# Deferring the scatter-add of expert blocks by one more trip in the MoE loop, with a longer chain of row-index registers in SBUF

A Trainium2 kernel in raw Bass, reviewed for correctness before it was run.

## The reference

~~~python
import math
import jax, jax.numpy as jnp
from jax import lax
import numpy as np
D_MODEL = 1024
BATCH = 1
SEQ = 1024
DEPTH = 1
CHUNK = 64
QBLOCK = 128
EPS = 1e-6
DN_HEADS = 4
DN_DK = 128
DN_DV = 128
CONV_K = 4
SA_HEADS = 4
SA_DQK = 128
SA_DV = 128
KV_RANK = 256
IDX_HEADS = 4
IDX_DIM = 64
IDX_TOPK_MAX = 256
SM_SCALE = SA_DQK ** -0.5
IDX_W_SCALE = (IDX_HEADS * IDX_DIM) ** -0.5
N_EXPERTS = 64
TOP_K = 8
N_GROUPS = 8
TOPK_GROUPS = 4
D_EXPERT = 256
D_SHARED = 256
ROUTED_SCALE = 2.5
MOE_BLOCK = 128
DN_QK = DN_HEADS * DN_DK
DN_V = DN_HEADS * DN_DV
CONV_DIM = 2 * DN_QK + DN_V
SA_Q = SA_HEADS * SA_DQK
IDX_Q = IDX_HEADS * IDX_DIM
IN_SIZES = (DN_QK, DN_QK, DN_V, DN_V, DN_HEADS, DN_HEADS, SA_Q, KV_RANK, IDX_Q, IDX_DIM, IDX_HEADS)
D_IN = 2 * DN_QK + 2 * DN_V + 2 * DN_HEADS + SA_Q + KV_RANK + IDX_Q + IDX_DIM + IDX_HEADS
MIX_WIDTH = DN_V + SA_HEADS * SA_DV
kernel_name = "hybrid_deltanet_dsa_moe_adaln_block"
def rms_norm(x, g):
    x32 = x.astype(jnp.float32)
    y = x32 * lax.rsqrt(jnp.mean(x32 * x32, axis=-1, keepdims=True) + EPS)
    return (y * g.astype(jnp.float32)).astype(x.dtype)
def layer_norm(x, g, b):
    x32 = x.astype(jnp.float32)
    mu = jnp.mean(x32, axis=-1, keepdims=True)
    xc = x32 - mu
    y = xc * lax.rsqrt(jnp.mean(xc * xc, axis=-1, keepdims=True) + EPS)
    return (y * g.astype(jnp.float32) + b.astype(jnp.float32)).astype(x.dtype)
def l2_normalize(x):
    x32 = x.astype(jnp.float32)
    return (x32 * lax.rsqrt(jnp.sum(x32 * x32, axis=-1, keepdims=True) + EPS)).astype(x.dtype)
def split_cols(a, sizes):
    offsets = []
    acc = 0
    for s in sizes[:-1]:
        acc += s
        offsets.append(acc)
    return jnp.split(a, offsets, axis=-1)
def causal_depthwise_conv(x, w):
    ch = x.shape[-1]
    return lax.conv_general_dilated(
        x, w[:, None, :].astype(x.dtype), window_strides=(1,),
        padding=[(w.shape[0] - 1, 0)], dimension_numbers=("NWC", "WIO", "NWC"),
        feature_group_count=ch)
def gated_delta_rule(q, k, v, g, beta):
    B, T, H, DK = q.shape
    DV = v.shape[-1]
    n = T // CHUNK
    f32 = jnp.float32
    def blk(a):
        a = a.astype(f32).reshape(B, n, CHUNK, H, *a.shape[3:])
        return jnp.swapaxes(a, 2, 3)
    q, k, v, g, beta = blk(q), blk(k), blk(v), blk(g), blk(beta)
    g = jnp.cumsum(g, axis=-1)
    pos = jnp.arange(CHUNK)
    causal = pos[:, None] >= pos[None, :]
    strict = pos[:, None] > pos[None, :]
    decay = jnp.exp(jnp.where(causal, g[..., :, None] - g[..., None, :], -jnp.inf))
    kb = k * beta[..., None]
    a_strict = jnp.where(strict, jnp.einsum("bnhid,bnhjd->bnhij", kb, k) * decay, 0.0)
    lhs = a_strict + jnp.eye(CHUNK, dtype=f32)
    rhs = jnp.concatenate([v * beta[..., None], kb * jnp.exp(g)[..., None]], axis=-1)
    sol = lax.linalg.triangular_solve(lhs, rhs, left_side=True, lower=True)
    u, w = sol[..., :DV], sol[..., DV:]
    qk = jnp.einsum("bnhid,bnhjd->bnhij", q, k) * decay
    q_dec = q * jnp.exp(g)[..., None]
    k_dec = k * jnp.exp(g[..., -1:] - g)[..., None]
    g_tot = jnp.exp(g[..., -1])
    def step(S, inp):
        q_c, qk_c, u_c, w_c, k_c, gt = inp
        v_new = u_c - jnp.einsum("bhcd,bhde->bhce", w_c, S)
        o = jnp.einsum("bhcd,bhde->bhce", q_c, S) + jnp.einsum("bhij,bhje->bhie", qk_c, v_new)
        S = S * gt[..., None, None] + jnp.einsum("bhcd,bhce->bhde", k_c, v_new)
        return S, o
    S0 = jnp.zeros((B, H, DK, DV), f32)
    xs = tuple(jnp.moveaxis(a, 1, 0) for a in (q_dec, qk, u, w, k_dec, g_tot))
    _, o = lax.scan(step, S0, xs)
    return jnp.swapaxes(jnp.moveaxis(o, 0, 1), 2, 3).reshape(B, T, H, DV)
def sparse_attention(q_lat, ckv, q_ix, k_ix, w_ix, topk):
    B, T, H, R = q_lat.shape
    nb = T // QBLOCK
    key_pos = jnp.arange(T)
    def to_blocks(a):
        return jnp.moveaxis(a.reshape(B, nb, QBLOCK, *a.shape[2:]), 1, 0)
    def attend_block(args):
        ql, qi, wi, start = args
        t = start + jnp.arange(QBLOCK)
        limit = (t // CHUNK + 1) * CHUNK
        admissible = key_pos[None, :] < limit[:, None]
        rel = jax.nn.relu(jnp.einsum("bqhd,bsd->bqhs", qi, k_ix))
        score = jnp.einsum("bqh,bqhs->bqs", wi, rel).astype(jnp.float32)
        score = jnp.where(admissible[None], score, -jnp.inf)
        _, idx = lax.top_k(score, topk)
        valid = idx < limit[None, :, None]
        kv = jax.vmap(lambda a, i: a[i])(ckv, idx)
        logits = jnp.einsum("bqhr,bqkr->bqhk", ql, kv).astype(jnp.float32) * SM_SCALE
        logits = jnp.where(valid[:, :, None, :], logits, -jnp.inf)
        p = jax.nn.softmax(logits, axis=-1).astype(kv.dtype)
        return jnp.einsum("bqhk,bqkr->bqhr", p, kv)
    starts = jnp.arange(nb) * QBLOCK
    out = lax.map(attend_block, (to_blocks(q_lat), to_blocks(q_ix), to_blocks(w_ix), starts))
    return jnp.moveaxis(out, 0, 1).reshape(B, T, H, R)
def token_mixers(h, w_in, conv_w, a_log, dt_bias, dn_norm_g, kv_norm_g, w_uk, w_uv,
                 idx_k_ln_g, idx_k_ln_b, topk):
    B, T, _ = h.shape
    proj = h @ w_in
    (q_dn, k_dn, v_dn, z_dn, b_dn, a_dn, q_sa, ckv, q_ix, k_ix, w_ix) = split_cols(proj, IN_SIZES)
    qkv = jax.nn.silu(causal_depthwise_conv(jnp.concatenate([q_dn, k_dn, v_dn], axis=-1), conv_w))
    q_dn, k_dn, v_dn = jnp.split(qkv, [DN_QK, 2 * DN_QK], axis=-1)
    q_dn = l2_normalize(q_dn.reshape(B, T, DN_HEADS, DN_DK)) * (DN_DK ** -0.5)
    k_dn = l2_normalize(k_dn.reshape(B, T, DN_HEADS, DN_DK))
    v_dn = v_dn.reshape(B, T, DN_HEADS, DN_DV)
    beta = jax.nn.sigmoid(b_dn.astype(jnp.float32))
    g = -jnp.exp(a_log.astype(jnp.float32)) * jax.nn.softplus(
        a_dn.astype(jnp.float32) + dt_bias.astype(jnp.float32))
    o_dn = gated_delta_rule(q_dn, k_dn, v_dn, g, beta).astype(h.dtype)
    o_dn = rms_norm(o_dn, dn_norm_g) * jax.nn.silu(z_dn.reshape(B, T, DN_HEADS, DN_DV))
    q_sa = q_sa.reshape(B, T, SA_HEADS, SA_DQK)
    ckv = rms_norm(ckv, kv_norm_g)
    q_lat = jnp.einsum("bthd,hrd->bthr", q_sa, w_uk)
    q_ix = q_ix.reshape(B, T, IDX_HEADS, IDX_DIM)
    k_ix = layer_norm(k_ix, idx_k_ln_g, idx_k_ln_b)
    w_ix = w_ix * IDX_W_SCALE
    o_lat = sparse_attention(q_lat, ckv, q_ix, k_ix, w_ix, topk)
    o_sa = jnp.einsum("bthr,hrd->bthd", o_lat, w_uv)
    return jnp.concatenate([o_dn.reshape(B, T, DN_V), o_sa.reshape(B, T, SA_HEADS * SA_DV)], axis=-1)
def moe_ffn(h, router_w, router_b, w_gate, w_up, w_down, s_gate, s_up, s_down):
    B, T, D = h.shape
    xt = h.reshape(-1, D)
    n_tok = xt.shape[0]
    scores = jax.nn.sigmoid((xt @ router_w).astype(jnp.float32))
    choice = scores + router_b.astype(jnp.float32)
    grouped = choice.reshape(n_tok, N_GROUPS, N_EXPERTS // N_GROUPS)
    group_score = jnp.sum(lax.top_k(grouped, 2)[0], axis=-1)
    _, top_groups = lax.top_k(group_score, TOPK_GROUPS)
    group_mask = jnp.any(top_groups[..., None] == jnp.arange(N_GROUPS), axis=1)
    expert_mask = jnp.repeat(group_mask, N_EXPERTS // N_GROUPS, axis=1)
    _, top_e = lax.top_k(jnp.where(expert_mask, choice, -jnp.inf), TOP_K)
    gate = jnp.take_along_axis(scores, top_e, axis=1)
    gate = gate / jnp.sum(gate, axis=-1, keepdims=True) * ROUTED_SCALE
    n_assign = n_tok * TOP_K
    flat_e = top_e.reshape(-1)
    order = jnp.argsort(flat_e)
    sorted_e = flat_e[order]
    sorted_tok = (order // TOP_K).astype(jnp.int32)
    sorted_gate = gate.reshape(-1)[order]
    counts = jnp.bincount(flat_e, length=N_EXPERTS)
    padded = (counts + MOE_BLOCK - 1) // MOE_BLOCK * MOE_BLOCK
    starts = jnp.cumsum(counts) - counts
    pad_ends = jnp.cumsum(padded)
    pad_starts = pad_ends - padded
    dest = pad_starts[sorted_e] + jnp.arange(n_assign) - starts[sorted_e]
    cap = n_assign + N_EXPERTS * MOE_BLOCK
    n_blocks = cap // MOE_BLOCK
    buf_tok = jnp.full((cap,), n_tok, jnp.int32).at[dest].set(sorted_tok)
    buf_gate = jnp.zeros((cap,), jnp.float32).at[dest].set(sorted_gate)
    blk_e = jnp.minimum(jnp.searchsorted(pad_ends, jnp.arange(n_blocks) * MOE_BLOCK, side="right"),
                        N_EXPERTS - 1)
    def expert_block(args):
        tok, gt, e = args
        xb = jnp.take(xt, tok, axis=0, mode="fill", fill_value=0)
        hb = jax.nn.silu(xb @ w_gate[e]) * (xb @ w_up[e])
        return (hb @ w_down[e]) * gt[:, None].astype(xb.dtype)
    y = lax.map(expert_block, (buf_tok.reshape(n_blocks, MOE_BLOCK),
                               buf_gate.reshape(n_blocks, MOE_BLOCK), blk_e))
    routed = jax.ops.segment_sum(y.reshape(cap, D), buf_tok, num_segments=n_tok)
    shared = (jax.nn.silu(xt @ s_gate) * (xt @ s_up)) @ s_down
    return (routed + shared).reshape(B, T, D)
def setup_inputs(seed: int = 0) -> dict:
    key = jax.random.key(seed)
    ks = jax.random.split(key, 32)
    f32 = jnp.float32
    L = DEPTH
    def nrm(k, shape, fan_in):
        return jax.random.normal(k, shape, f32) * (fan_in ** -0.5)
    def gain(k, shape):
        return 1.0 + 0.02 * jax.random.normal(k, shape, f32)
    x = jax.random.normal(ks[0], (BATCH, SEQ, D_MODEL), f32)
    c = jax.random.normal(ks[1], (BATCH, D_MODEL), f32)
    ada_w = 0.02 * jax.random.normal(ks[2], (L, D_MODEL, 6 * D_MODEL), f32)
    ada_b = 0.02 * jax.random.normal(ks[3], (L, 6 * D_MODEL), f32)
    norm1_g = gain(ks[4], (L, D_MODEL))
    w_in = nrm(ks[5], (L, D_MODEL, D_IN), D_MODEL)
    conv_w = nrm(ks[6], (L, CONV_K, CONV_DIM), CONV_K)
    a_log = jnp.log(jax.random.uniform(ks[7], (L, DN_HEADS), f32, 1.0, 16.0))
    dt = jnp.exp(jax.random.uniform(ks[8], (L, DN_HEADS), f32, math.log(1e-3), math.log(1e-1)))
    dt_bias = dt + jnp.log(-jnp.expm1(-dt))
    dn_norm_g = gain(ks[9], (L, DN_DV))
    kv_norm_g = gain(ks[10], (L, KV_RANK))
    w_uk = nrm(ks[11], (L, SA_HEADS, KV_RANK, SA_DQK), KV_RANK)
    w_uv = nrm(ks[12], (L, SA_HEADS, KV_RANK, SA_DV), KV_RANK)
    idx_k_ln_g = gain(ks[13], (L, IDX_DIM))
    idx_k_ln_b = 0.02 * jax.random.normal(ks[14], (L, IDX_DIM), f32)
    w_out = nrm(ks[15], (L, MIX_WIDTH, D_MODEL), MIX_WIDTH)
    norm2_g = gain(ks[16], (L, D_MODEL))
    router_w = nrm(ks[17], (L, D_MODEL, N_EXPERTS), D_MODEL)
    router_b = 0.01 * jax.random.normal(ks[18], (L, N_EXPERTS), f32)
    exp_w_gate = nrm(ks[19], (L, N_EXPERTS, D_MODEL, D_EXPERT), D_MODEL)
    exp_w_up = nrm(ks[20], (L, N_EXPERTS, D_MODEL, D_EXPERT), D_MODEL)
    exp_w_down = nrm(ks[21], (L, N_EXPERTS, D_EXPERT, D_MODEL), D_EXPERT)
    sh_w_gate = nrm(ks[22], (L, D_MODEL, D_SHARED), D_MODEL)
    sh_w_up = nrm(ks[23], (L, D_MODEL, D_SHARED), D_MODEL)
    sh_w_down = nrm(ks[24], (L, D_SHARED, D_MODEL), D_SHARED)
    final_g = gain(ks[25], (D_MODEL,))
    return {"x": x, "c": c, "ada_w": ada_w, "ada_b": ada_b, "norm1_g": norm1_g, "w_in": w_in,
            "conv_w": conv_w, "a_log": a_log, "dt_bias": dt_bias, "dn_norm_g": dn_norm_g,
            "kv_norm_g": kv_norm_g, "w_uk": w_uk, "w_uv": w_uv, "idx_k_ln_g": idx_k_ln_g,
            "idx_k_ln_b": idx_k_ln_b, "w_out": w_out, "norm2_g": norm2_g, "router_w": router_w,
            "router_b": router_b, "exp_w_gate": exp_w_gate, "exp_w_up": exp_w_up,
            "exp_w_down": exp_w_down, "sh_w_gate": sh_w_gate, "sh_w_up": sh_w_up,
            "sh_w_down": sh_w_down, "final_g": final_g}
def reference(x, c, ada_w, ada_b, norm1_g, w_in, conv_w, a_log, dt_bias, dn_norm_g, kv_norm_g,
              w_uk, w_uv, idx_k_ln_g, idx_k_ln_b, w_out, norm2_g, router_w, router_b,
              exp_w_gate, exp_w_up, exp_w_down, sh_w_gate, sh_w_up, sh_w_down, final_g):
    T = x.shape[1]
    topk = min(IDX_TOPK_MAX, T // 4)
    cond = jax.nn.silu(c)
    for l in range(DEPTH):
        mod = (cond @ ada_w[l] + ada_b[l])[:, None, :]
        sh1, sc1, gt1, sh2, sc2, gt2 = jnp.split(mod, 6, axis=-1)
        h = rms_norm(x, norm1_g[l]) * (1 + sc1) + sh1
        mix = token_mixers(h, w_in[l], conv_w[l], a_log[l], dt_bias[l], dn_norm_g[l], kv_norm_g[l],
                           w_uk[l], w_uv[l], idx_k_ln_g[l], idx_k_ln_b[l], topk)
        x = x + gt1 * (mix @ w_out[l])
        h = rms_norm(x, norm2_g[l]) * (1 + sc2) + sh2
        x = x + gt2 * moe_ffn(h, router_w[l], router_b[l], exp_w_gate[l], exp_w_up[l], exp_w_down[l],
                              sh_w_gate[l], sh_w_up[l], sh_w_down[l])
    return rms_norm(x, final_g)
_drawn_inputs = setup_inputs
def setup_inputs(seed=0):
    import zlib
    import numpy as np
    out = dict(_drawn_inputs(seed))
    spreads = {}
    factors = {'dn_norm_g': 2.858,
     'kv_norm_g': 4.052,
     'idx_k_ln_g': 4.206,
     'idx_k_ln_b': 5.072,
     'final_g': 2.802}
    for name, (base, spread) in spreads.items():
        noise = np.random.default_rng([zlib.crc32(name.encode()), seed]).standard_normal(out[name].shape)
        drawn = base * np.exp(spread * noise) if base else spread * noise
        out[name] = __import__('jax').numpy.asarray(drawn.astype(out[name].dtype))
    for name, factor in factors.items():
        out[name] = (out[name] * factor).astype(out[name].dtype)
    return out
~~~

## The kernel before

This version passed the check below.

Parts that the change does not touch are left out, as marked.

~~~python
from contextlib import ExitStack
import concourse.bass as bass
import numpy as np
from concourse import mybir
F32, I32, U32 = mybir.dt.float32, mybir.dt.int32, mybir.dt.uint32
ALU, ACT = mybir.AluOpType, mybir.ActivationFunctionType
AX = mybir.AxisListType
P = 128
D, T = 1024, 1024
NT, NK = T // P, D // P
HALF = 512
EPS = 1e-6
H, DH = 4, 128
CONV_K, CHUNK = 4, 64
KV_R, IX_H, IX_D, TOPK = 256, 4, 64, 256
SM_SCALE, IX_SCALE = DH ** -0.5, (IX_H * IX_D) ** -0.5
NE, NG, TOP_G, TOP_E, FE = 64, 8, 4, 8, 256
ROUTED = 2.5
CAP = T // P
NEG, TAKEN, TAKEN_CUT = -1e30, -3e38, -2e38
C_Q, C_K, C_V, C_Z, C_BA, C_QSA, C_CKV, C_QIX, C_KIX = 0, 512, 1024, 1536, 2048, 2056, 2568, 2824, 3080
AUX = KV_R + IX_D + IX_H + 2 * H
V_ADAB, V_N1, V_N2, V_C, V_KVG, V_KG, V_KB, V_DG, V_ROWS = 0, 48, 56, 64, 72, 74, 75, 76, 77
SEL_TILES = range(TOPK // P, NT)
ROUNDS = TOPK // 8
# ... lines 26 to 36 left out
def build(nc, x, c, ada_w, ada_b, norm1_g, w_in, conv_w, a_log, dt_bias, dn_norm_g, kv_norm_g, w_uk, w_uv,
# ... lines 38 to 40 left out
    with ctx:
        def sb(name, shape, dt=F32):
            return ctx.enter_context(nc.sbuf_tensor(name, shape, dt))
        def sem(name):
            return ctx.enter_context(nc.semaphore(name))
        xn_dram = nc.dram_tensor("xn_tokens", (T + P, D), F32).ap()
        acc_dram = nc.dram_tensor("moe_sum", (T + P, D), F32).ap()
        table_dram = nc.dram_tensor("dispatch", (P * NE * CAP, 2), I32).ap()
        arena = sb("arena", [P, 193 * 256])
        KB = 256
# ... lines 51 to 53 left out
        R_QKV, R_QSA, R_KV, R_Z, R_SC, R_PAN = 32, 80, 96, 128, 144, 161
# ... lines 55 to 82 left out
        CT = at(R_SC, 5 * HALF).rearrange("p (l n) -> p l n", l=5)
        X, XT, P1 = at(R_SC + 10, HALF), at(R_SC + 12, HALF), at(R_SC + 14, HALF)
        wT = at(30, HALF)
        R_DM = R_KV
# ... lines 87 to 100 left out
        sg, hm, hmT, upb = (at(92 + i, FE) for i in range(4))
        tbl = at(128, NE * CAP * 2).bitcast(I32)
        condrep = at(132, NK * P).rearrange("p (k n) -> p k n", k=NK)
        ytmp = [at(136 + 2 * i, HALF) for i in range(2)]
# ... lines 105 to 108 left out
        x3 = at(0, NT * D).rearrange("p (t d) -> p t d", t=NT)
        ident = sb("ident", [P, P])
        ones = sb("ones", [P, P])
        tri = sb("tri", [P, P])
        after = sb("after", [P, P])
        before = sb("before", [P, P])
        half = sb("half", [P, 2, P])
        vecs = sb("vecs", [V_ROWS, P])
        cwr = sb("cwr", [48, P])
        vT = sb("vT", [P, V_ROWS + 48])
        cond = sb("cond", [P, NK])
        A1, B1, A2, B2 = (sb(n, [P, NK]) for n in ("A1", "B1", "A2", "B2"))
        epsc = sb("epsc", [P, 4])
        st = sb("st", [P, 4, NT * H * 2])
        gates = sb("gates", [P, 10, NT * H])
        rowc = sb("rowc", [P, 2 * H])
        pre = [sb(f"pre{i}", [P, HALF + 3]) for i in range(2)]
        ints = sb("ints", [1, 2 * NE + 1], I32)
        m8 = sb("m8", [P, 8])
        lowm = sb("lowm", [P, NG, NG])
        rb = sb("rb", [P, NE])
        erow = sb("erow", [P, NE])
        pay = pre[0][:, 0:128].bitcast(I32)
        d8 = pre[0][:, 128:192]
        di = [pre[0][:, 192 + 64 * i:256 + 64 * i].bitcast(I32) for i in range(2)]
        dest_i = pre[0][:, 320:384].bitcast(I32)
        gsm = pre[1][:, 0:128].rearrange("p (a n) -> p a n", a=2)
        cni = pre[1][:, 128:192].bitcast(I32)
        nbf = pre[1][:, 192:256]
        nbc = pre[1][0:NE, 256:384]
        idx_now, idx_prev, idx_zero = (sb(n, [P, 1], I32) for n in ("idx_now", "idx_prev", "idx_zero"))
        psum = ctx.enter_context(nc.psum_tensor("psum", [P, 8 * HALF], F32))
        def bank(b, n=1):
            return psum[:, b * HALF:(b + n) * HALF]
        def heads(ap):
            return ap.rearrange("p (h n) -> p h n", h=H)
        def per_head(col):
            return col.unsqueeze(2).to_broadcast([P, H, DH])
        def each_head(mask):
            return mask.unsqueeze(1).to_broadcast([P, H, P])
        w_in_k = w_in.rearrange("o (k p) n -> p (o k) n", p=P)
        ada_k = ada_w.rearrange("o (k p) n -> p (o k) n", p=P)
        w_out_k = w_out.rearrange("o (k p) n -> p (o k) n", p=P)
        rw_k = router_w.rearrange("o (k p) n -> p (o k) n", p=P)
        sg_k = sh_w_gate.rearrange("o (k p) n -> p (o k) n", p=P)
        su_k = sh_w_up.rearrange("o (k p) n -> p (o k) n", p=P)
        sd_k = sh_w_down.rearrange("o (k p) n -> p (o k) n", p=P)
        PANELS = [(f"ada{i}", HALF, [(ada_k, i * HALF, HALF, 0)]) for i in (0, 1, 2, 3)]
        PANELS += [("aux", AUX, [(w_in_k, C_CKV, KV_R, 0), (w_in_k, C_KIX, IX_D + IX_H, KV_R),
# ... lines 158 to 166 left out
        NBUF = len(panel)
        PAN = {n: i for i, (n, _, _) in enumerate(PANELS)}
# ... lines 169 to 177 left out
        GROUPS = [("hT", k, hf, "act" if k % 2 else "dve") for hf in range(2) for k in range(NK)]
# ... lines 179 to 187 left out
        GIDX = {g[:3]: i for i, g in enumerate(GROUPS)}
# ... lines 189 to 192 left out
        RING = 4
# ... lines 194 to 238 left out
        TILE = lambda t: slice(t * P, (t + 1) * P)
        HSL = lambda h: slice(h * DH, (h + 1) * DH)
# ... lines 241 to 247 left out
        def sa_evac(act, t):
            act.wait_ge(s_oT_full, t + 1)
            act.activation(qsaT[:, :, TILE(t)], heads(bank(3)), ACT.Copy).then_inc(s_sa_ready, 1)
        @block.sync
        def _(sp):
# ... lines 253 to 262 left out
            for i, (name, cols, parts) in enumerate(PANELS):
# ... lines 264 to 281 left out
                for src, c0, n, o in parts:
                    sp.dma_start(pan(name)[:, :, o:o + n], src[:, :, c0:c0 + n]).then_inc(pan_in[i % NBUF], 16)
            for t in range(NT):
                sp.wait_ge(s_xh2_ready, t + 1)
                sp.dma_start(xn_dram[TILE(t), :], xh2[:, t, :]).then_inc(s_xn_out, 16)
            sp.wait_ge(s_xn_out, 16 * NT)
            sp.wait_ge(s_h2_act, NT)
# ... lines 289 to 292 left out
            def load_expert(e, i):
                gu = wslot[i][:, 0:4096].rearrange("p (k n) -> p k n", k=NK)
                dn_w = wslot[i][:, 4096:6144].rearrange("p (k n) -> p k n", k=2)
                arrived = s_w_in0 if i == 0 else s_w_in1
                sp.dma_start(gu[:, :, 0:FE], gate_k[bass.ds(e, 1)].rearrange("a p k n -> (a p) k n")).then_inc(arrived, 16)
                sp.dma_start(gu[:, :, FE:HALF], up_k[bass.ds(e, 1)].rearrange("a p k n -> (a p) k n")).then_inc(arrived, 16)
                sp.dma_start(dn_w, down_k[bass.ds(e, 1)].rearrange("a p k n -> (a p) k n")).then_inc(arrived, 16)
            for i in range(2):
                load_expert(i, i)
# ... lines 302 to 305 left out
            for t in range(NT):
                sp.wait_ge(s_o_ready, t + 1)
                sp.dma_start(out[0, TILE(t), :], xg if t % 2 == 0 else xTm).then_inc(out_done[t % 2], 16)
            for done in out_done:
                sp.wait_ge(done, 8 * NT)
        @block.gpsimd
        def _(pool):
# ... lines 313 to 317 left out
            pool.affine_select(out=ident[:, :], in_=ident[:, :], compare_op=ALU.not_equal, fill=1.0, base=0,
                               pattern=[[-1, P]], channel_multiplier=1).then_inc(consts_ready, 1)
            pool.affine_select(out=before[:, :], in_=ones[:, :], compare_op=ALU.is_gt, fill=0.0, base=0,
                               pattern=[[1, P]], channel_multiplier=-1).then_inc(consts_ready, 1)
            pool.affine_select(out=after[:, :], in_=ones[:, :], compare_op=ALU.is_gt, fill=0.0, base=0,
                               pattern=[[-1, P]], channel_multiplier=1).then_inc(consts_ready, 1)
            pool.affine_select(out=tri[:, :], in_=ones[:, :], compare_op=ALU.is_ge, fill=0.0, base=0,
                               pattern=[[1, P]], channel_multiplier=-1).then_inc(consts_ready, 1)
            pool.memset(epsc[:, 0:1], EPS).then_inc(consts_ready, 1)
            pool.memset(epsc[:, 1:2], 1.0).then_inc(consts_ready, 1)
            for p in pre:
                pool.memset(p[:, 0:3], 0.0).then_inc(consts_ready, 1)
# ... lines 330 to 336 left out
            pool.wait_ge(s_sa_ready, NT)
            pool.iota(xi, pattern=[[1, P]], base=0, channel_multiplier=0).then_inc(s_dn_consts, 1)
            pool.iota(ji, pattern=[[0, P]], base=0, channel_multiplier=1).then_inc(s_dn_consts, 1)
            pool.affine_select(out=gtm, in_=ones[:, :], compare_op=ALU.is_gt, fill=0.0, base=0,
                               pattern=[[1, P]], channel_multiplier=-1).then_inc(s_dn_consts, 1)
            pool.memset(S_st, 0.0).then_inc(s_dn_consts, 1)
            pool.wait_ge(s_dn_consts, 4)
# ... lines 344 to 362 left out
            pool.affine_select(out=lowm[:, :, :], in_=ones[:, 0:NG * NG].rearrange("p (a b) -> p a b", a=NG),
                               compare_op=ALU.is_gt, fill=0.0, base=0, pattern=[[1, NG], [-1, NG]],
                               channel_multiplier=0).then_inc(s_small_done, 1)
            pool.iota(di[0][:, 0:NE], pattern=[[T, NE]], base=1, channel_multiplier=0).then_inc(s_small_done, 1)
            pool.wait_ge(s_small_done, 2)
            pool.tensor_copy(erow[:, :], di[0][:, 0:NE]).then_inc(s_small_done, 1)
            pool.iota(pay.rearrange("p (t k two) -> p t k two", t=NT, two=2)[:, :, :, 0:1],
                      pattern=[[P, NT], [0, TOP_E], [0, 1]], base=0, channel_multiplier=1).then_inc(s_small_done, 1)
            tv = tbl.rearrange("p (n two) -> p n two", two=2)
            pool.iota(tv[:, :, 0:1], pattern=[[0, NE * CAP], [0, 1]], base=T, channel_multiplier=1).then_inc(s_tbl_init, 1)
            pool.iota(tv[:, :, 1:2], pattern=[[0, NE * CAP], [0, 1]], base=0, channel_multiplier=0).then_inc(s_tbl_init, 1)
            pool.wait_ge(s_y1_full, 2 * NT)
            pool.memset(ysb, 0.0).then_inc(s_tbl_init, 1)
            pool.wait_ge(s_tbl_init, 3)
            pool.dma_start(table_dram.rearrange("(p n) two -> p (n two)", p=P), tbl).then_inc(s_tbl_out, 16)
            pool.dma_start(xn_dram[T:T + P, :], ysb).then_inc(s_pads_out, 16)
            pool.dma_start(acc_dram[T:T + P, :], ysb).then_inc(s_scattered, 16)
            pool.wait_ge(s_tbl_out, 16)
            pool.wait_ge(s_pads_out, 16)
            pool.wait_ge(s_scattered, 16)
            for t in range(NT):
                pool.wait_ge(s_ssg_ready, 2 * (t + 1))
                if t:
                    pool.wait_ge(s_shT_full, t)
                pool.tensor_tensor(hm, sg, upb, ALU.mult).then_inc(s_shm_ready, 1)
            for t in range(NT):
                pool.wait_ge(s_lists_ready, t + 1)
                for k in range(TOP_E):
                    j = t * TOP_E + k
                    pool.indirect_dma_start(table_dram, bass.IndirectOffsetOnAxis(dest_i[:, j:j + 1], 0),
                                            pay[:, 2 * j:2 * j + 2], None).then_inc(s_slots_out, 16)
            pool.wait_ge(s_slots_out, 16 * NT * TOP_E)
            pool.dma_start(tbl, table_dram.rearrange("(p n) two -> p (n two)", p=P)).then_inc(s_tbl_in, 16)
            pool.iota(idx_now[:, 0:1], pattern=[[0, 1]], base=T, channel_multiplier=1).then_inc(s_idx_g, 1)
            pool.memset(xg, 0.0).then_inc(s_moe_zero, 1)
            pool.iota(idx_zero[:, 0:1], pattern=[[0, 1]], base=0, channel_multiplier=0).then_inc(s_moe_zero, 1)
            pool.wait_ge(s_moe_zero, 2)
            pool.wait_ge(s_idx_g, 1)
            pool.wait_ge(s_tbl_in, 16)
            pool.wait_ge(s_xn_out, 16 * NT)
            for done in acc_out:
                pool.wait_ge(done, 8 * NT)
            pool.wait_ge(s_cnt_ready, 1)
            def scatter(g):
                pool.wait_ge(s_y_act, g + 1)
                pool.sem_inc(s_paced, 1)
                pool.wait_ge(s_y_dve, g + 1)
                pool.sem_inc(s_paced, 1)
                pool.wait_ge(s_scattered, 16 * g + 16)
                pool.sem_inc(s_paced, 1)
                pool.indirect_dma_start(acc_dram, bass.IndirectOffsetOnAxis(idx_prev[:, 0:1], 0), ysb, None,
                                        compute_op=ALU.add).then_inc(s_scattered, 16)
            with pool.Fori(0, NE) as e:
                nb = pool.value_load(ints[0:1, bass.ds(e, 1)], min_val=1, max_val=CAP)
                b0 = pool.value_load(ints[0:1, bass.ds(e + NE, 1)], min_val=0, max_val=NE * CAP)
                with pool.Fori(0, nb) as b:
                    g = pool.snap(b0 + b)
                    pool.wait_ge(s_scattered, 16 * g + 16)
                    pool.tensor_tensor(idx_prev[:, 0:1], idx_now[:, 0:1], idx_zero[:, 0:1], ALU.add).then_inc(s_idx_s, 1)
                    pool.wait_ge(s_idx_s, g + 1)
                    pool.sem_inc(s_paced, 1)
                    pool.wait_ge(s_xg_read, g + 1)
                    pool.tensor_tensor(idx_now[:, 0:1], tbl[:, bass.ds((e * CAP + b) * 2, 1)], idx_zero[:, 0:1],
                                       ALU.add).then_inc(s_idx_g, 1)
                    pool.wait_ge(s_idx_g, g + 2)
                    pool.sem_inc(s_paced, 1)
                    pool.indirect_dma_start(xg, None, xn_dram, bass.IndirectOffsetOnAxis(idx_now[:, 0:1], 0)).then_inc(s_gathered, 16)
                    scatter(g)
            total = pool.value_load(ints[0:1, 2 * NE:2 * NE + 1], min_val=NE, max_val=NE * CAP)
            pool.wait_ge(s_scattered, 16 * total + 16)
            pool.tensor_tensor(idx_prev[:, 0:1], idx_now[:, 0:1], idx_zero[:, 0:1], ALU.add).then_inc(s_idx_s, 1)
            pool.wait_ge(s_idx_s, total + 1)
            pool.sem_inc(s_paced, 1)
            pool.wait_ge(s_xg_read, total + 1)
            pool.sem_inc(s_paced, 1)
            pool.indirect_dma_start(xg, None, xn_dram, bass.IndirectOffsetOnAxis(idx_now[:, 0:1], 0)).then_inc(s_gathered, 16)
            scatter(total)
            pool.wait_ge(s_scattered, 16 * total + 32)
            pool.sem_inc(s_paced, 1)
            for t in range(NT):
                pool.dma_start(x3[:, t, :], acc_dram[TILE(t), :]).then_inc(s_acc_in, 16)
        @block.scalar
        def _(act):
            def copy(out_, in_, **kw):
                return act.activation(out_, in_, ACT.Copy, **kw)
            chain = [0]
            def link(ins):
                chain[0] += 1
                ins.then_inc(av, 1)
                act.wait_ge(av, chain[0])
            act.wait_ge(vT_ready, 1)
            act.activation(cond[:, :], vT[:, V_C:V_C + NK], ACT.Silu).then_inc(cond_ready, 1)
            act.wait_ge(x_in, 16 * NT)
            for t in range(NT):
                link(act.activation(sqx, xt_in[:, t, :], ACT.Square, accum_out=st[:, 0, t:t + 1]))
            act.wait_ge(consts_ready, 16)
            act.activation(st[:, 1, 0:NT], st[:, 0, 0:NT], ACT.Sqrt, scale=1.0 / D, bias=epsc[:, 0:1]).then_inc(rms_ready, 1)
            def group(name, i, j):
                g = GIDX[(name, i, j)]
# ... lines 462 to 479 left out
            act.activation(st[:, 3, 8:16], st[:, 3, 0:8], ACT.Sqrt, scale=1.0 / KV_R, bias=epsc[:, 0:1])
            act.activation(st[:, 2, 16:24], st[:, 2, 8:16], ACT.Sqrt, scale=1.0 / IX_D, bias=epsc[:, 0:1]).then_inc(stats_rooted, 1)
            for u in range(len(SEL_TILES) * H):
                n = (SEL_TILES[u // H] + 1) * P
# ... lines 484 to 494 left out
            act.wait_ge(gate_act, 2)
            act.activation(gates[:, 5, :], gates[:, 4, :], ACT.Ln, bias=epsc[:, 1:2]).then_inc(gate_act, 1)
            act.wait_ge(gc_full, 1)
            NC = NT * H
# ... lines 499 to 558 left out
            act.wait_ge(nrm_full, 8)
            act.activation(st[:, 0, :], bank(7)[:, 0:NT * 8], ACT.Sqrt, bias=epsc[:, 0:1]).then_inc(s_nrm_ready, 1)
            for t in range(NT):
                for i, dst in enumerate((knT, kbT, qnT, qdT)):
                    act.wait_ge(s_t_full, 4 * t + i + 1)
                    copy(dst, bank(3 + i)).then_inc(s_t_act, 1)
                act.wait_ge(s_dd_ready, t + 1)
                act.activation(ET, ET, ACT.Exp).then_inc(s_dd_exp, 1)
# ... lines 567 to 573 left out
                for cc in range(2):
                    R = slice(cc * CHUNK, (cc + 1) * CHUNK)
# ... lines 576 to 581 left out
            act.wait_ge(s_oz_ready, NT)
            act.activation(st[:, 1, 0:NC], st[:, 1, 32:64], ACT.Sqrt, scale=1.0 / DH, bias=epsc[:, 0:1]).then_inc(s_orms_ready, 1)
            for t in range(NT):
                act.wait_ge(s_ont_full, t + 1)
                copy(qkvT[:, 0:H, TILE(t)], heads(bank(t % 2)), scale=vT[:, V_DG:V_DG + 1]).then_inc(s_dnT_ready, 1)
            for t in range(NT):
                act.wait_ge(s_y1_read, 2 * (NT + t + 1))
                act.activation(junk, x2[:, t, :], ACT.Square, accum_out=st[:, 0, t:t + 1]).then_inc(s_ssq2_ready, 1)
                act.wait_ge(s_ssq2_ready, t + 1)
                act.activation(st[:, 1, t:t + 1], st[:, 0, t:t + 1], ACT.Sqrt, scale=1.0 / D, bias=epsc[:, 0:1]).then_inc(s_rms2_ready, 1)
            for m in range(0, 16, 2):
                hf, k = m // 8, m % 8
# ... lines 594 to 599 left out
            for t in range(NT):
# ... lines 601 to 610 left out
                act.wait_ge(s_sy_full, 2 * t + 1)
                copy(ysh[t % 2][:, 0:HALF], bank(7)).then_inc(s_sy_act, 1)
                act.wait_ge(s_sy_full, 2 * t + 2)
                copy(ysh[t % 2][:, HALF:D], bank(0)).then_inc(s_sy_act, 1)
                act.wait_ge(s_sy_act, 2 * t + 2)
                act.dma_start(acc_dram[TILE(t), :], ysh[t % 2]).then_inc(acc_out[t % 2], 16)
            for done in acc_out:
                act.wait_ge(done, 8 * NT)
            tf = tbl.bitcast(F32)
            def x_evac():
                for k in range(4):
                    ins = act.activation(xTm[:, k * P:(k + 1) * P], bank(0)[:, k * P:(k + 1) * P], ACT.Identity,
                                         scale=A2[:, k:k + 1], bias=B2[:, k:k + 1])
                ins.then_inc(s_xT_act, 1)
            act.wait_ge(s_cnt_ready, 1)
            act.wait_ge(s_tbl_in, 16)
            act.wait_ge(s_xg_read, 2)
            x_evac()
            act.activation(epsc[:, 2:3], epsc[:, 0:1], ACT.Copy).then_inc(s_y_act, 1)
            with act.Fori(0, NE) as e:
                nb = act.value_load(ints[0:1, bass.ds(e, 1)], min_val=1, max_val=CAP)
                b0 = act.value_load(ints[0:1, bass.ds(e + NE, 1)], min_val=0, max_val=NE * CAP)
                with act.Fori(0, nb) as b:
                    g = act.snap(b0 + b)
                    act.wait_ge(s_gu_full, g + 1)
                    act.activation(sg, bank(2)[:, 0:FE], ACT.Silu).then_inc(s_silu_done, 1)
                    act.wait_ge(s_hT_full, g + 1)
                    copy(hmT, bank(3)[:, 0:FE]).then_inc(s_hT_ready, 1)
                    act.wait_ge(s_xg_read, g + 3)
                    x_evac()
                    act.wait_ge(s_scattered, 16 * g + 32)
                    act.wait_ge(s_y_full, 2 * g + 1)
                    copy(ysb[:, 0:HALF], bank(4), scale=tf[:, bass.ds((e * CAP + b) * 2 + 1, 1)]).then_inc(s_y_act, 1)
            for t in range(NT):
                act.wait_ge(s_x3_ready, t + 1)
                act.activation(ysb, x3[:, t, :], ACT.Square, accum_out=st[:, 0, t:t + 1]).then_inc(s_ssq3_ready, 1)
                act.wait_ge(s_ssq3_ready, t + 1)
                act.activation(st[:, 1, t:t + 1], st[:, 0, t:t + 1], ACT.Sqrt, scale=1.0 / D, bias=epsc[:, 0:1]).then_inc(s_rms3_ready, 1)
        @block.tensor
        def _(pe):
            def mm(out_, lhsT, rhs, first, last):
                return pe.matmul(out_, lhsT, rhs, start=first, stop=last)
            def panel_in(name):
                i = PAN[name]
                pe.wait_ge(pan_in[i % NBUF], landed[i])
                return pan(name)
            pe.wait_ge(consts_ready, 16)
            pe.wait_ge(vecs_in, 16 * 11)
            pe.transpose(bank(7)[:, 0:V_ROWS], vecs[:, :], ident[0:V_ROWS, 0:V_ROWS])
            pe.transpose(bank(7)[:, P:P + 48], cwr[:, :], ident[0:48, 0:48]).then_inc(vecs_turned, 1)
            pe.wait_ge(cond_ready, 1)
            def ada_columns(names, base):
                for i, name in enumerate(names):
                    w = panel_in(name)
                    for j in range(4):
                        for k in range(NK):
                            ins = mm(bank(6)[:, base + 4 * i + j:base + 4 * i + j + 1], w[:, k, j * P:(j + 1) * P],
                                     cond[:, k:k + 1], k == 0, k == NK - 1)
                    ins.then_inc(pan_used, 1)
# ... lines 670 to 684 left out
            for t in range(NT):
# ... lines 686 to 688 left out
                ins.then_inc(ring_full, 1)
            def channels(name, j, w, c0, more=None):
                for hf in range(2):
                    b = begin(name, j, hf)
# ... lines 693 to 713 left out
            for u in range(len(SEL_TILES) * H):
# ... lines 715 to 717 left out
                R = slice((h % 2) * IX_D, (h % 2) * IX_D + IX_D)
# ... lines 719 to 725 left out
            NC = NT * H
# ... lines 727 to 809 left out
            for t in range(NT):
# ... lines 811 to 858 left out
                for cc in range(2):
                    R = slice(cc * CHUNK, (cc + 1) * CHUNK)
# ... lines 861 to 865 left out
                    for h in range(H):
                        C = slice(h * DH + cc * CHUNK, h * DH + (cc + 1) * CHUNK)
# ... lines 868 to 871 left out
                    for h in range(H):
                        C = slice(h * DH + cc * CHUNK, h * DH + (cc + 1) * CHUNK)
# ... lines 874 to 960 left out
            def turn_x():
                for k in range(NK):
                    ins = pe.transpose(bank(0, 2)[:, k * P:(k + 1) * P], xg[:, k * P:(k + 1) * P], ident[:, :])
                ins.then_inc(s_xg_read, 1)
            pe.wait_ge(s_sy_act, 2 * NT)
            pe.wait_ge(s_cnt_ready, 1)
            pe.drain().then_inc(s_xg_read, 1)
            pe.wait_ge(s_gathered, 16)
            turn_x()
            with pe.Fori(0, NE // 2) as pair:
                for i in range(2):
                    e = pair * 2 + i
                    gu = wslot[i][:, 0:4096].rearrange("p (k n) -> p k n", k=NK)
                    dw = wslot[i][:, 4096:6144].rearrange("p (k n) -> p k n", k=2)
                    nb = pe.value_load(ints[0:1, bass.ds(e, 1)], min_val=1, max_val=CAP)
                    b0 = pe.value_load(ints[0:1, bass.ds(e + NE, 1)], min_val=0, max_val=NE * CAP)
                    with pe.Fori(0, nb) as b:
                        g = pe.snap(b0 + b)
                        pe.wait_ge(s_w_in0 if i == 0 else s_w_in1, pair * 48 + 48)
                        pe.wait_ge(s_xT_act, g + 1)
                        pe.wait_ge(s_xT_dve, g + 1)
                        for k in range(NK):
                            ins = mm(bank(2), xTm[:, k * P:(k + 1) * P], gu[:, k, :], k == 0, k == NK - 1)
                        ins.then_inc(s_gu_full, 1)
                        pe.wait_ge(s_gathered, 16 * g + 32)
                        turn_x()
                        pe.wait_ge(s_hm_ready, g + 1)
                        for k in range(2):
                            ins = pe.transpose(bank(3)[:, k * P:(k + 1) * P], hm[:, k * P:(k + 1) * P], ident[:, :])
                        ins.then_inc(s_hT_full, 1)
                        pe.wait_ge(s_hT_ready, g + 1)
                        pe.wait_ge(s_y_act, g + 1)
                        pe.wait_ge(s_y_dve, g + 1)
                        for n in range(2):
                            for k in range(2):
                                ins = mm(bank(4 + n), hmT[:, k * P:(k + 1) * P], dw[:, k, n * HALF:(n + 1) * HALF], k == 0, k == 1)
                            ins.then_inc(s_y_full, 1)
                    pe.drain().then_inc(s_w_used, 1)
        @block.vector
        def _(dve):
            chain = [0]
            def link(ins):
                chain[0] += 1
                ins.then_inc(dv, 1)
                dve.wait_ge(dv, chain[0])
            tt, ts, stt = dve.tensor_tensor, dve.tensor_scalar, dve.scalar_tensor_tensor
            dve.wait_ge(vecs_turned, 1)
            dve.tensor_copy(vT[:, 0:V_ROWS], bank(7)[:, 0:V_ROWS])
            link(dve.tensor_copy(vT[:, V_ROWS:V_ROWS + 48], bank(7)[:, P:P + 48]))
            dve.engine_nop().then_inc(vT_ready, 1)
            dve.wait_ge(rms_ready, 1)
            link(dve.reciprocal(st[:, 2, 0:NT], st[:, 1, 0:NT]))
            for t in range(NT):
                ts(xt_in[:, t, :], xt_in[:, t, :], st[:, 2, t:t + 1], None, ALU.mult).then_inc(xhat_ready, 1)
            def modulation(A, B, n_row, c_sh, c_sc):
                tt(B[:, :], bank(6)[:, 0:8], vT[:, c_sh:c_sh + 8], ALU.add)
# ... lines 1017 to 1019 left out
            modulation(A1, B1, V_N1, 0, 8)
            dve.engine_nop().then_inc(ab1_ready, 1)
            def group(name, i, j):
                g = GIDX[(name, i, j)]
# ... lines 1024 to 1051 left out
            for k in range(2):
                for hf in range(2):
                    ts(ckvT[:, k, hf * HALF:(hf + 1) * HALF], group("ckvT", k, hf), vT[:, V_KVG + k:V_KVG + k + 1],
                       None, ALU.mult).then_inc(free, 1)
            for hf in range(2):
                ts(kixT[:, hf * HALF:(hf + 1) * HALF], group("kixT", 0, hf), vT[:, V_KG:V_KG + 1], vT[:, V_KB:V_KB + 1],
                   ALU.mult, ALU.add).then_inc(free, 1)
            for u in range(len(SEL_TILES) * H):
# ... lines 1060 to 1066 left out
                else:
                    ts(score[t], rel[u % 2][:, 0:n], w, None, ALU.mult).then_inc(rel_used, 1)
            dve.wait_ge(gate_act, 3)
            link(stt(out=gates[:, 1, :], in0=gates[:, 2, :], scalar=0.0, in1=gates[:, 5, :], op0=ALU.max, op1=ALU.add))
# ... lines 1071 to 1073 left out
            NC = NT * H
# ... lines 1075 to 1112 left out
            for u in range(NT * H + 1):
                if u < NT * H:
# ... lines 1115 to 1122 left out
                    dve.wait_ge(s_lg_ready, u + 1)
                    ts(st[:, 1, u:u + 1], st[:, 0, u:u + 1], -SM_SCALE, None, ALU.mult).then_inc(s_mx_ready, 1)
                if u:
                    pt_evac(u - 1)
# ... lines 1127 to 1145 left out
            for t in range(NT):
# ... lines 1147 to 1153 left out
                dve.wait_ge(s_knqn_ready, 2 * t + 2)
                dve.engine_nop().then_inc(s_kk_full, 1)
                tt(heads(kb), heads(kn), per_head(gates[:, 0, col]), ALU.mult).then_inc(s_kk_full, 1)
                dve.engine_nop().then_inc(s_kk_full, 1)
                tt(heads(qd), heads(qn), per_head(gates[:, 3, col]), ALU.mult).then_inc(s_kk_full, 1)
                dve.wait_ge(s_gb_full, t + 1)
                link(tt(heads(ET), heads(bank(7)), per_head(gates[:, 2, col]), ALU.subtract))
                ts(ET, ET, 0.0, None, ALU.min).then_inc(s_dd_ready, 1)
                dve.wait_ge(s_dd_exp, t + 1)
                link(tt(heads(ET), heads(ET), each_head(tri[:, :]), ALU.mult))
# ... lines 1164 to 1199 left out
            link(tt(gt1[:, HALF:D], gt1[:, HALF:D], bank(5), ALU.add))
            dve.engine_nop().then_inc(s_gt1_ready, 1)
            dve.wait_ge(pan_used, PAN["ada9"] + 1)
            modulation(A2, B2, V_N2, 24, 32)
            dve.engine_nop().then_inc(s_ab2_ready, 1)
            dve.wait_ge(pan_used, PAN["ada11"] + 1)
            tt(gt2[:, 0:HALF], gt2[:, 0:HALF], bank(4), ALU.add)
            tt(gt2[:, HALF:D], gt2[:, HALF:D], bank(5), ALU.add).then_inc(s_gt2_ready, 1)
            for gi in range(2 * NT):
                n, t = gi // NT, gi % NT
                N = slice(n * HALF, (n + 1) * HALF)
# ... lines 1211 to 1214 left out
            for t in range(NT):
                dve.wait_ge(s_rms2_ready, t + 1)
                link(dve.reciprocal(st[:, 2, t:t + 1], st[:, 1, t:t + 1]))
                ts(xh2[:, t, :], x2[:, t, :], st[:, 2, t:t + 1], None, ALU.mult).then_inc(s_xh2_ready, 1)
            for m in range(1, 16, 2):
                hf, k = m // 8, m % 8
# ... lines 1221 to 1244 left out
            E = lambda a, t: a[:, t * NE:(t + 1) * NE]
            for t in range(NT):
                link(dve.max(m8[:, :], E(r_ch, t)))
                link(dve.match_replace(E(r_v, t), m8[:, :], E(r_ch, t), TAKEN))
            ts(r_mk, r_v, TAKEN_CUT, None, ALU.is_lt).then_inc(s_mask_ready, 1)
            dve.wait_ge(s_mask_ready, 1)
            link(tt(r_gt, r_sc, r_mk, ALU.mult))
# ... lines 1252 to 1257 left out
            link(tt(r_v, r_v, r_mk, ALU.mult))
            link(ts(cni, bank(2)[:, 0:NE], float(P - 1), None, ALU.add))
            link(ts(cni, cni, 7, None, ALU.arith_shift_right))
            link(ts(nbf, cni, 1.0, None, ALU.max))
            dve.tensor_copy(ints[0:1, 0:NE], nbf[0:1, :]).then_inc(s_nbr_ready, 1)
            for t in range(NT):
                ins = dve.max(d8[:, t * 8:t * 8 + 8], E(r_v, t))
            link(ins)
            link(ts(di[0][:, :], d8[:, :], -1.0, None, ALU.add))
            ts(di[1][:, :], di[0][:, :], 7, None, ALU.arith_shift_right)
            link(ts(di[0][:, :], di[0][:, :], P - 1, 9, ALU.bitwise_and, ALU.logical_shift_left))
            link(tt(dest_i[:, :], di[0][:, :], di[1][:, :], ALU.bitwise_or))
# ... lines 1270 to 1276 left out
                dve.wait_ge(s_lists_ready, t + 1)
            dve.wait_ge(s_nbt_full, 1)
            dve.tensor_copy(nbc, bank(3)[0:NE, 0:P]).then_inc(s_nbt_ready, 1)
            dve.wait_ge(s_bs_full, 1)
            dve.tensor_copy(ints[0:1, NE:2 * NE], bank(3)[0:1, P:P + NE])
            tt(ints[0:1, 2 * NE:2 * NE + 1], bank(3)[0:1, P + NE - 1:P + NE], nbf[0:1, NE - 1:NE], ALU.add).then_inc(s_cnt_ready, 1)
            dve.wait_ge(s_cnt_ready, 1)
            tf = tbl.bitcast(F32)
            def x_evac():
                for k in range(4, NK):
                    ins = ts(xTm[:, k * P:(k + 1) * P], bank(0, 2)[:, k * P:(k + 1) * P], A2[:, k:k + 1], B2[:, k:k + 1],
                             ALU.mult, ALU.add)
                ins.then_inc(s_xT_dve, 1)
            dve.wait_ge(s_tbl_in, 16)
            for done in acc_out:
                dve.wait_ge(done, 8 * NT)
            dve.wait_ge(s_xg_read, 2)
            x_evac()
            dve.engine_nop().then_inc(s_y_dve, 1)
            with dve.Fori(0, NE) as e:
                nb = dve.value_load(ints[0:1, bass.ds(e, 1)], min_val=1, max_val=CAP)
                b0 = dve.value_load(ints[0:1, bass.ds(e + NE, 1)], min_val=0, max_val=NE * CAP)
                with dve.Fori(0, nb) as b:
                    g = dve.snap(b0 + b)
                    dve.wait_ge(s_silu_done, g + 1)
                    tt(hm, sg, bank(2)[:, FE:2 * FE], ALU.mult).then_inc(s_hm_ready, 1)
                    dve.wait_ge(s_xg_read, g + 3)
                    x_evac()
                    dve.wait_ge(s_scattered, 16 * g + 32)
                    dve.wait_ge(s_y_full, 2 * g + 2)
                    ts(ysb[:, HALF:D], bank(5), tf[:, bass.ds((e * CAP + b) * 2 + 1, 1)], None, ALU.mult).then_inc(s_y_dve, 1)
            def finish(t):
                dst = xg if t % 2 == 0 else xTm
                dve.wait_ge(s_rms3_ready, t + 1)
                link(dve.reciprocal(st[:, 2, t:t + 1], st[:, 1, t:t + 1]))
                if t >= 2:
                    dve.wait_ge(out_done[t % 2], 16 * (t // 2))
                stt(out=dst, in0=x3[:, t, :], scalar=st[:, 2, t:t + 1], in1=fg, op0=ALU.mult, op1=ALU.mult).then_inc(s_o_ready, 1)
            dve.wait_ge(s_acc_in, 16 * NT)
            for t in range(NT):
                link(tt(x3[:, t, :], x3[:, t, :], gt2, ALU.mult))
                tt(x3[:, t, :], x3[:, t, :], x2[:, t, :], ALU.add).then_inc(s_x3_ready, 1)
                if t:
                    finish(t - 1)
            finish(NT - 1)
_INS = ["x", "c", "ada_w", "ada_b", "norm1_g", "w_in", "conv_w", "a_log", "dt_bias", "dn_norm_g", "kv_norm_g", "w_uk",
        "w_uv", "idx_k_ln_g", "idx_k_ln_b", "w_out", "norm2_g", "router_w", "router_b", "exp_w_gate", "exp_w_up",
        "exp_w_down", "sh_w_gate", "sh_w_up", "sh_w_down", "final_g"]
_OUTS = [((1, T, D), "float32")]
def kernel(**inputs):
# ... lines 1327 to 1332 left out
    for name in _INS:
        a = _np.ascontiguousarray(inputs[name])
        arrays[f"in_{name}_dram"] = a
        args.append(nc.dram_tensor(f"in_{name}_dram", a.shape, _mybir.dt.from_np(a.dtype), kind="ExternalInput").ap())
    for i, (shape, dtype) in enumerate(_OUTS):
        dt = _mybir.dt.from_np(_np.dtype(dtype))
        args.append(nc.dram_tensor(f"out_{i}_dram", shape, dt, kind="ExternalOutput").ap())
# ... lines 1340 to 1344 left out
~~~

## The change

The Pool queue gathers token rows for each expert block and scatter-adds the finished blocks into `acc_dram`. The change lets each scatter trail its gather by two trips instead of one, so that the next gather is issued without waiting for the block two before it to finish. Row indices move through `idx_now`, `idx_last`, `idx_hold` and `idx_out` so that the right rows accompany `ysb` when it is scattered. Semaphore thresholds in the Pool, Activation, Vector and Tensor queues shift by one trip, and one additional scatter after the loop drains the last block.

~~~diff
--- before.py
+++ after.py
@@ -135,9 +135,10 @@
         gsm = pre[1][:, 0:128].rearrange("p (a n) -> p a n", a=2)
         cni = pre[1][:, 128:192].bitcast(I32)
         nbf = pre[1][:, 192:256]
         nbc = pre[1][0:NE, 256:384]
-        idx_now, idx_prev, idx_zero = (sb(n, [P, 1], I32) for n in ("idx_now", "idx_prev", "idx_zero"))
+        idx_now, idx_last, idx_hold, idx_out, idx_zero = (sb(n, [P, 1], I32) for n in (
+            "idx_now", "idx_last", "idx_hold", "idx_out", "idx_zero"))
         psum = ctx.enter_context(nc.psum_tensor("psum", [P, 8 * HALF], F32))
         def bank(b, n=1):
             return psum[:, b * HALF:(b + n) * HALF]
         def heads(ap):
@@ -392,53 +393,56 @@
                     pool.indirect_dma_start(table_dram, bass.IndirectOffsetOnAxis(dest_i[:, j:j + 1], 0),
                                             pay[:, 2 * j:2 * j + 2], None).then_inc(s_slots_out, 16)
             pool.wait_ge(s_slots_out, 16 * NT * TOP_E)
             pool.dma_start(tbl, table_dram.rearrange("(p n) two -> p (n two)", p=P)).then_inc(s_tbl_in, 16)
-            pool.iota(idx_now[:, 0:1], pattern=[[0, 1]], base=T, channel_multiplier=1).then_inc(s_idx_g, 1)
+            for rows in (idx_now, idx_last, idx_hold):
+                pool.iota(rows[:, 0:1], pattern=[[0, 1]], base=T, channel_multiplier=1).then_inc(s_idx_s, 1)
             pool.memset(xg, 0.0).then_inc(s_moe_zero, 1)
             pool.iota(idx_zero[:, 0:1], pattern=[[0, 1]], base=0, channel_multiplier=0).then_inc(s_moe_zero, 1)
             pool.wait_ge(s_moe_zero, 2)
-            pool.wait_ge(s_idx_g, 1)
+            pool.wait_ge(s_idx_s, 3)
             pool.wait_ge(s_tbl_in, 16)
             pool.wait_ge(s_xn_out, 16 * NT)
             for done in acc_out:
                 pool.wait_ge(done, 8 * NT)
             pool.wait_ge(s_cnt_ready, 1)
+            def gather(g):
+                pool.indirect_dma_start(xg, None, xn_dram, bass.IndirectOffsetOnAxis(idx_now[:, 0:1], 0)).then_inc(s_gathered, 16)
+            def shift(dst, src, done):
+                pool.tensor_tensor(dst[:, 0:1], src[:, 0:1], idx_zero[:, 0:1], ALU.add).then_inc(s_idx_s, 1)
+                pool.wait_ge(s_idx_s, done)
+                pool.sem_inc(s_paced, 1)
             def scatter(g):
+                pool.wait_ge(s_scattered, 16 * g + 16)
+                pool.sem_inc(s_paced, 1)
+                shift(idx_out, idx_hold, 3 * g + 4)
+                shift(idx_hold, idx_last, 3 * g + 5)
+                shift(idx_last, idx_now, 3 * g + 6)
                 pool.wait_ge(s_y_act, g + 1)
                 pool.sem_inc(s_paced, 1)
                 pool.wait_ge(s_y_dve, g + 1)
                 pool.sem_inc(s_paced, 1)
-                pool.wait_ge(s_scattered, 16 * g + 16)
-                pool.sem_inc(s_paced, 1)
-                pool.indirect_dma_start(acc_dram, bass.IndirectOffsetOnAxis(idx_prev[:, 0:1], 0), ysb, None,
+                pool.indirect_dma_start(acc_dram, bass.IndirectOffsetOnAxis(idx_out[:, 0:1], 0), ysb, None,
                                         compute_op=ALU.add).then_inc(s_scattered, 16)
             with pool.Fori(0, NE) as e:
                 nb = pool.value_load(ints[0:1, bass.ds(e, 1)], min_val=1, max_val=CAP)
                 b0 = pool.value_load(ints[0:1, bass.ds(e + NE, 1)], min_val=0, max_val=NE * CAP)
                 with pool.Fori(0, nb) as b:
                     g = pool.snap(b0 + b)
-                    pool.wait_ge(s_scattered, 16 * g + 16)
-                    pool.tensor_tensor(idx_prev[:, 0:1], idx_now[:, 0:1], idx_zero[:, 0:1], ALU.add).then_inc(s_idx_s, 1)
-                    pool.wait_ge(s_idx_s, g + 1)
-                    pool.sem_inc(s_paced, 1)
                     pool.wait_ge(s_xg_read, g + 1)
                     pool.tensor_tensor(idx_now[:, 0:1], tbl[:, bass.ds((e * CAP + b) * 2, 1)], idx_zero[:, 0:1],
                                        ALU.add).then_inc(s_idx_g, 1)
-                    pool.wait_ge(s_idx_g, g + 2)
+                    pool.wait_ge(s_idx_g, g + 1)
                     pool.sem_inc(s_paced, 1)
-                    pool.indirect_dma_start(xg, None, xn_dram, bass.IndirectOffsetOnAxis(idx_now[:, 0:1], 0)).then_inc(s_gathered, 16)
+                    gather(g)
                     scatter(g)
             total = pool.value_load(ints[0:1, 2 * NE:2 * NE + 1], min_val=NE, max_val=NE * CAP)
-            pool.wait_ge(s_scattered, 16 * total + 16)
-            pool.tensor_tensor(idx_prev[:, 0:1], idx_now[:, 0:1], idx_zero[:, 0:1], ALU.add).then_inc(s_idx_s, 1)
-            pool.wait_ge(s_idx_s, total + 1)
-            pool.sem_inc(s_paced, 1)
             pool.wait_ge(s_xg_read, total + 1)
             pool.sem_inc(s_paced, 1)
-            pool.indirect_dma_start(xg, None, xn_dram, bass.IndirectOffsetOnAxis(idx_now[:, 0:1], 0)).then_inc(s_gathered, 16)
+            gather(total)
             scatter(total)
-            pool.wait_ge(s_scattered, 16 * total + 32)
+            scatter(total + 1)
+            pool.wait_ge(s_scattered, 16 * total + 48)
             pool.sem_inc(s_paced, 1)
             for t in range(NT):
                 pool.dma_start(x3[:, t, :], acc_dram[TILE(t), :]).then_inc(s_acc_in, 16)
         @block.scalar
@@ -625,9 +629,9 @@
             act.wait_ge(s_cnt_ready, 1)
             act.wait_ge(s_tbl_in, 16)
             act.wait_ge(s_xg_read, 2)
             x_evac()
-            act.activation(epsc[:, 2:3], epsc[:, 0:1], ACT.Copy).then_inc(s_y_act, 1)
+            act.activation(epsc[:, 2:3], epsc[:, 0:1], ACT.Copy).then_inc(s_y_act, 2)
             with act.Fori(0, NE) as e:
                 nb = act.value_load(ints[0:1, bass.ds(e, 1)], min_val=1, max_val=CAP)
                 b0 = act.value_load(ints[0:1, bass.ds(e + NE, 1)], min_val=0, max_val=NE * CAP)
                 with act.Fori(0, nb) as b:
@@ -637,9 +641,9 @@
                     act.wait_ge(s_hT_full, g + 1)
                     copy(hmT, bank(3)[:, 0:FE]).then_inc(s_hT_ready, 1)
                     act.wait_ge(s_xg_read, g + 3)
                     x_evac()
-                    act.wait_ge(s_scattered, 16 * g + 32)
+                    act.wait_ge(s_scattered, 16 * g + 48)
                     act.wait_ge(s_y_full, 2 * g + 1)
                     copy(ysb[:, 0:HALF], bank(4), scale=tf[:, bass.ds((e * CAP + b) * 2 + 1, 1)]).then_inc(s_y_act, 1)
             for t in range(NT):
                 act.wait_ge(s_x3_ready, t + 1)
@@ -988,10 +992,10 @@
                         for k in range(2):
                             ins = pe.transpose(bank(3)[:, k * P:(k + 1) * P], hm[:, k * P:(k + 1) * P], ident[:, :])
                         ins.then_inc(s_hT_full, 1)
                         pe.wait_ge(s_hT_ready, g + 1)
-                        pe.wait_ge(s_y_act, g + 1)
-                        pe.wait_ge(s_y_dve, g + 1)
+                        pe.wait_ge(s_y_act, g + 2)
+                        pe.wait_ge(s_y_dve, g + 2)
                         for n in range(2):
                             for k in range(2):
                                 ins = mm(bank(4 + n), hmT[:, k * P:(k + 1) * P], dw[:, k, n * HALF:(n + 1) * HALF], k == 0, k == 1)
                             ins.then_inc(s_y_full, 1)
@@ -1291,9 +1295,9 @@
             for done in acc_out:
                 dve.wait_ge(done, 8 * NT)
             dve.wait_ge(s_xg_read, 2)
             x_evac()
-            dve.engine_nop().then_inc(s_y_dve, 1)
+            dve.engine_nop().then_inc(s_y_dve, 2)
             with dve.Fori(0, NE) as e:
                 nb = dve.value_load(ints[0:1, bass.ds(e, 1)], min_val=1, max_val=CAP)
                 b0 = dve.value_load(ints[0:1, bass.ds(e + NE, 1)], min_val=0, max_val=NE * CAP)
                 with dve.Fori(0, nb) as b:
@@ -1301,9 +1305,9 @@
                     dve.wait_ge(s_silu_done, g + 1)
                     tt(hm, sg, bank(2)[:, FE:2 * FE], ALU.mult).then_inc(s_hm_ready, 1)
                     dve.wait_ge(s_xg_read, g + 3)
                     x_evac()
-                    dve.wait_ge(s_scattered, 16 * g + 32)
+                    dve.wait_ge(s_scattered, 16 * g + 48)
                     dve.wait_ge(s_y_full, 2 * g + 2)
                     ts(ysb[:, HALF:D], bank(5), tf[:, bass.ds((e * CAP + b) * 2 + 1, 1)], None, ALU.mult).then_inc(s_y_dve, 1)
             def finish(t):
                 dst = xg if t % 2 == 0 else xTm
~~~

## The check

The check is the build for the chip, then a run in the instruction-level simulator with its race detector on. The run must end, and the outputs must be finite and agree with the reference within bounds. The ways it can end:

A. it passes
B. a data race: two accesses to the same memory (SBUF, PSUM or DRAM) that nothing orders, a PSUM bank conflict among them
C. a semaphore race: a wait that different increments can meet, or an increment or clear that is not ordered with a wait and can change what the wait sees
D. deadlock or hang: instructions wait on each other for ever, whether the build finds the cycle, the simulator stops, or the run times out
E. NaN or inf turns up in an output or on the way
F. wrong values: finite, but they differ from the reference by more than the check allows
G. a read of memory that was never written or still holds another tile's data, or an access out of bounds
H. the build refuses the kernel: no space, an operand or instruction that the hardware rules do not allow, or a check of the builder such as low-precision accumulation
I. the chip stops the program with an error

## The review, before the run

Numbering: gather g loads block g, and `scatter(g)` should now write block g-2. The pads DMA gives `s_scattered` its first 16.

**Index chain.** `idx_now`, `idx_last` and `idx_hold` start at T+p.
- After `idx_now` takes table(g), the shifts run out←hold, hold←last, last←now.
- Trip 0: out=pads, hold=pads, last=tbl(0).
- Trip 1: out=pads, hold=tbl(0), last=tbl(1).
- Trip 2: out=tbl(0). So `scatter(g)` uses tbl(g-2).
- At the end, `scatter(total)` uses tbl(total-2) and `scatter(total + 1)` uses tbl(total-1). The duplicate tbl(total-1) left in `idx_last` is never scattered.

**s_idx_s and s_idx_g.** Three iotas give 3, and each scatter adds three, matching `3 * g + 4`, `+5`, `+6`, with no gap into trip g+1 (3g+7). `s_idx_g` loses its iota increment, and its wait drops to `g + 1` to match.

**Index hazards.**
- `idx_out` is rewritten only after `wait_ge(s_scattered, 16 * g + 16)`, which means `scatter(g-1)` has finished reading it.
- Each shift is waited on before its source is overwritten, which also covers Pool's cores not being ordered with one another.
- `idx_now` is rewritten after `s_xg_read` g+1. That is the turn of gather g-1, itself behind `s_gathered`. The shift that reads `idx_now` has been waited on too.

**ysb.**
- `s_y_act` and `s_y_dve` start at 2, and block k raises them to k+3.
- `scatter(g)` waits for g+1, so block g-2 is done; trips 0 and 1 pass on the initial 2 and add zeros to pad rows.
- Block k writes `ysb` after `16 * g + 48`, which is the pads plus scatters 0..k+1. The last of these is the scatter of block k-1.
- Block 0 waits for 48, so it cannot spoil the two zero scatters. One buffer is enough.

**acc_dram.** One scatter is in flight at a time, so accumulates of the same token cannot overlap.

**PSUM banks 4 and 5.** PE waits for `g + 2` on both counters, meaning block g-1 has been evacuated. At g=0 the initial 2 suffices. Banks 0 to 3, `hm`, `hmT` and `xTm` keep their previous ordering.

**Deadlock.**
- `scatter(g)` needs block g-2. That block needs gather g-1, for the turn ahead in PE trip g-2, and `scatter(g-1)`. Both were issued earlier.
- The last block waits for 16(total-1)+48 = 16·total+32, supplied by `scatter(total)`.
- PE's last trip needs 16·total+16 on `s_gathered`, supplied by `gather(total)`.
- `scatter(total + 1)` needs total+2 on the y counters: 2 initial plus total blocks.
- The final wait, `16 * total + 48`, equals the pads plus total+2 scatters.

**Tail.** `x3` loads follow that wait. The reuse of `ysb` by the Square and of `xg` by `finish` comes after `s_acc_in`. The last gather was turned before Vector passed `s_xg_read` total+2.

**Space and build.** Two more [P, 1] tensors are negligible: visible SBUF use is about 206 KiB against roughly 208 usable. The new register expressions have the same form as existing ones; `pair * 48 + 48` already multiplies by a number that is not a power of two. Every register-valued wait is still followed by an instruction.

**Numerics.** The index copies are 32-bit integer adds on Pool, and the gate scale `tf` is still indexed by the producing block.

**Least trusted place.** `.then_inc(s_y_act, 2)` and `engine_nop().then_inc(s_y_dve, 2)` are the only visible compute increments that are not 1. The Trainium skill's quick reference says compute semaphores go up by 1. A builder that enforces this would refuse the kernel. If the value is honoured, the counts work, since every wait is greater-or-equal and each counter has one producer. The API takes a value, so refusal looks unlikely.

Chances: A 76%, B 4%, C 3%, D 4%, E 1%, F 2%, G 1%, H 8%, I 1%.

Forecast: A

## The result

The version passed the check.

## Why

The pass is explained by the index chain and the wait thresholds, which moved together. No run with a part left out is shown, so the slips below are reasoned and not run.

**Which rows go with `ysb`.** `scatter(g)` shifts `idx_hold` into `idx_out`, then `idx_last` into `idx_hold`, then `idx_now` into `idx_last`.
- All three sources start at T+p, and `idx_now` takes the rows of block 0 before the first shift. Trips 0 and 1 therefore scatter to pad rows, and trip 2 carries the rows of block 0.
- After the loop, `scatter(total)` carries block total-2 and `scatter(total + 1)` carries block total-1.
- The order of the shifts matters. With the three shifts in the reverse order, all registers would hold the newest rows and blocks would be added to the wrong tokens.
- The three iotas bring `s_idx_s` to 3 and each scatter adds 3, so `3 * g + 4` to `3 * g + 6` fit every trip.

**Rewriting `idx_out`.** The first line of `scatter(g)` is `pool.wait_ge(s_scattered, 16 * g + 16)`. The pads DMA gives 16 and scatters 0 to g-1 give 16·g, so the DMA that read the old `idx_out` has finished. The previous version had the same wait further down, after `idx_prev` had been guarded separately. Here it had to move above the shifts. Left below them, `idx_out` could change under a DMA in flight.

**One `ysb` for two trips of delay.** Block k writes after `16 * g + 48` with g = k. That is the pads plus scatters 0 to k+1, and `scatter(k+1)` carries block k-1. In the other direction, `scatter(g)` waits for g+1 on both y counters. These start at 2, so for g ≥ 2 the count means block g-2 is written. With `+ 32` kept, block 0 could write while the zero scatter of trip 1 still read the buffer.

**PSUM banks 4 and 5.** The Tensor queue waits for `g + 2`. The initial 2 lets trip 0 through, and in later trips the count means block g-1 was copied out. Had the initial increments stayed at 1, the Tensor queue in trip 0 would wait for a second y increment. Only the copies of block 0 give it, and they come after the matmuls behind that wait. The run would hang.

**No cycle.** `scatter(g)` needs block g-2. That block needs `gather(g-1)` and `scatter(g-1)`, both issued earlier on Pool. The last block needs 16(total-1)+48 = 16·total+32, which `scatter(total)` completes. `scatter(total + 1)` needs total+2 on the y counters, which is 2 plus total blocks. The closing wait, `16 * total + 48`, equals the pads plus total+2 scatters.

**The accumulates.** Only one scatter is in flight at a time, so adds from two scatters to one token cannot overlap. Within one DMA the rows are distinct: a token picks an expert at most once, and the pad rows are T+p.

The evidence does not settle whether every wait is needed, nor whether the added distance saves time. No timing is shown. It does settle that the builder takes a compute increment of 2 and that the simulated counts work with it.

## On a chip

The Trainium skill's page "Trainium Kernel Development and Optimization" says that compute semaphores must increment by 1, while `then_inc(s_y_act, 2)` and `then_inc(s_y_dve, 2)` add 2. Whether the chip honours that in one step is not shown by a simulator pass. Nothing shown ran on a chip.

## The review in hindsight

The forecast was right. What decided it was giving every scatter a number and a block: "`scatter(g)` should now write block g-2". Each threshold was then checked against that numbering, including trips 0 and 1 and the two scatters after the loop. The line "The last of these is the scatter of block k-1" closed the most tempting suspicion, that one `ysb` was too few for a delay of two trips.

The step on deadlock was also sound. It named what each block needs and showed that Pool issues it earlier, then matched the final counts with their suppliers.

The place of least trust, the increments of 2, was a fair choice, since the skill page and the code disagree on the face of it. The build accepted them. The review gave 8% to a build refusal of any kind and said how the counts would work if the value were honoured, which is what happened. No real flaw stands out.

## What to carry to other kernels

When a pipeline stage is moved one trip later, write down which block each trip now handles, then recompute every threshold on both sides: the initial credit, the wait of each producer and consumer, and the trips after the loop. A longer delay does not by itself need a second buffer: check that the writer waits for every earlier transfer that reads the buffer, that each transfer waits for its own block to be written, and that these waits close no cycle. Row indices in SBUF that an indirect DMA in flight reads must be rewritten only after that DMA's full completion count.
